# A change to a kernel

A Trainium2 kernel in Tile. Each change is traced through the code before it is run; then its result is given, and at the end why.

## The inputs

From the reference program:

~~~python
D_MODEL = 1024
BATCH = 1
SEQ = 256
DEPTH = 2
CHUNK = 64
Q_BLOCK = 128
NORM_EPS = 1e-6
NEG_INF = -1e30
N_EVEN = (DEPTH + 1) // 2
N_ODD = DEPTH // 2
RWKV_HEAD_DIM = 64
RWKV_WIDTH = D_MODEL // 2
RWKV_HEADS = RWKV_WIDTH // RWKV_HEAD_DIM
DECAY_LORA = 64
ICLR_LORA = 64
GATE_LORA = 160
RWKV_GN_EPS = 1e-5 * RWKV_HEAD_DIM
RWKV_SPLITS = (RWKV_WIDTH, 2 * RWKV_WIDTH, 3 * RWKV_WIDTH,
               3 * RWKV_WIDTH + DECAY_LORA, 3 * RWKV_WIDTH + DECAY_LORA + ICLR_LORA)
RWKV_COLS = 3 * RWKV_WIDTH + DECAY_LORA + ICLR_LORA + GATE_LORA
S5_WIDTH = D_MODEL - RWKV_WIDTH
S5_GROUP = 16
S5_GROUPS = S5_WIDTH // S5_GROUP
S5_STATE = 64
S5_DT_MIN = 1e-3
S5_DT_MAX = 1e-1
IN_COLS = RWKV_COLS + S5_WIDTH
MIX_WIDTH = RWKV_WIDTH + S5_WIDTH
DIFF_HEAD_DIM = 64
DIFF_V_DIM = 2 * DIFF_HEAD_DIM
DIFF_HEADS = D_MODEL // DIFF_V_DIM
DIFF_WIDTH = DIFF_HEADS * DIFF_V_DIM
MEM_LEN = 256
MEM_HEADS = 4
MEM_HEAD_DIM = D_MODEL // MEM_HEADS
D_FF = 2816
N_EXPERTS = 8
TOP_K = 2
~~~

## The kernel

This version passes the check below. Parts that the changes do not touch are left out, as marked.

~~~python
import math
from contextlib import ExitStack
import concourse.bass as bass
import concourse.tile as tile
from concourse import mybir
from concourse._compat import with_exitstack
F32 = mybir.dt.float32
F32R = mybir.dt.float32r
I32 = mybir.dt.int32
AF = mybir.ActivationFunctionType
ALU = mybir.AluOpType
AX = mybir.AxisListType
PSUM = bass.MemoryType.PSUM
D = 1024
T = 256
# ... lines 16 to 21 left out
MAGIC = 1.5 * 2 ** 23
GELU_C = math.sqrt(2.0 / math.pi)
# ... lines 24 to 36 left out
NCOLS = _at
def _layout(spec):
    d, at = {}, 0
    for name, n in spec:
        d[name] = (at, at + n)
        at += n
# ... lines 43 to 49 stand in the diff
    dbg = dbg or {}
    def pool(name, bufs, **kw):
        return ctx.enter_context(tc.tile_pool(name=name, bufs=bufs, **kw))
    const = pool("const", 1)
    sm = pool("sm", 3)
    W = {}
    def scoped(cx, name, bufs, **kw):
        return cx.enter_context(tc.tile_pool(name=name, bufs=bufs, reuse_waits="tile", **kw))
    def weight_pools(cx, raw, split, per=4):
        W["per"] = per
        W["raw"] = scoped(cx, "rawp", raw)
        W["spl"] = scoped(cx, "wp", split)
    ps_fl = pool("ps_fl", 2, space=PSUM)
    cst = const.tile([128, NCONST], F32, name="cst")
    cols = const.tile([128, NCOLS], F32, name="cols")
    def C(name):
        lo, hi = CONST[name]
        return cst[:, lo:hi]
    def col(name, i=0):
        lo, hi = COLS[name]
        return cols[:, lo + i:lo + i + 1]
    ident = C("ident")
    mhalf = const.tile([128, 32], F32, name="mhalf")
    nc.gpsimd.memset(mhalf, -0.5)
    def bcast_row(ap_row, n):
        return bass.AP(tensor=ap_row.tensor, offset=ap_row.offset, ap=[[0, 128], [1, n]])
    def chunks(src, nk=8, cw=512):
        per = W["per"]
        for r in range(0, nk, per):
            raw = W["raw"].tile([128, per * cw], F32, name="raw", tag="raw")
# ... lines 80 to 91 left out
        nc.tensor.matmul(out, lhsT=lt[1], rhs=r[0], start=False, stop=stop, **kw)
    def mm(out, lt, r, start=True, stop=True, **kw):
        nc.tensor.matmul(out, lhsT=lt, rhs=r, start=start, stop=stop, **kw)
    def rsqrt_small(dst, src, n, scale, eps, sm=sm):
# ... lines 96 to 105 stand in the diff
        return hn
    def transpose_split(src, dh, dl, c0, b, psp, tag, n=8):
        for g in range(0, n, 4):
            pt = psp.tile([128, 4, 128], F32, name="pt", tag=tag)
            for c in range(4):
                nc.tensor.transpose(pt[:, c], src[:, (g + c) * 128:(g + c + 1) * 128], ident)
            s = slice(c0 + g, c0 + g + 4)
            t = slice(b * 128, (b + 1) * 128)
            nc.scalar.activation(dh[:, s, t], pt, AF.Copy)
            nc.vector.tensor_tensor(dl[:, s, t], pt, dh[:, s, t], op=ALU.subtract)
# ... lines 116 to 127 stand in the diff
            p = [psp.tile([128, 512], F32, name="pm", tag=tag) for b in range(2)]
            for k, wh, wl in chunks(wsrc[n]):
                for b in range(2):
                    t = slice(b * 128, (b + 1) * 128)
                    mm3(p[b], (xt[0][:, k, t], xt[1][:, k, t]), (wh, wl), k == 0, k == 7)
            for b in range(2):
                evac(n, b, p[b])
    f2 = "p a b -> p (a b)"
    def bc(x, n):
        return x[:, None, :].to_broadcast([128, n, x.shape[1]])
    cright = ExitStack()
# ... lines 139 to 145 stand in the diff
    hk = scoped(cx, "hk", 1)
# ... lines 147 to 166 stand in the diff
    def feat_linear(src, groups, cw=512):
        for k, wh, wl in chunks(src, 8, cw):
            for p, m0, width, first in groups:
                mm3(p, (wh[:, m0:m0 + width], wl[:, m0:m0 + width]), (xt[0][:, k], xt[1][:, k]),
                    k == 0 and first, k == 7, skip_group_check=True)
    n16 = [0]
    def p16():
        n16[0] += 1
        return s5.tile([128, 16], F32, name=f"s5c{n16[0]}")
    def c16(name):
        lo, hi = COLS[name]
        return cols[:, lo:hi]
    gts, gstt, gtt = nc.gpsimd.tensor_scalar, nc.vector.scalar_tensor_tensor, nc.gpsimd.tensor_tensor
    rho, fr, fh, fl = [p16() for _ in range(4)]
# ... lines 181 to 187 stand in the diff
            n[0] += 1
            return sp.tile([128, 16], F32, name=f"s5t{n[0]}")
        dt, lr, th, tnh, nr, rr, sn_, cs_, cq, ra = [p16() for _ in range(10)]
        nc.gpsimd.memset(halfpi, math.pi / 2)
        nc.scalar.activation(dt, c16("log_dt"), AF.Exp)
        gtt(lr, c16("lam_re"), dt, op=ALU.mult)
        gtt(th, c16("lam_im"), dt, op=ALU.mult)
        nc.scalar.activation(rho, lr, AF.Exp)
        nc.scalar.activation(tnh, lr, AF.Tanh, scale=0.5)
        gts(nr, th, 1.0 / TWO_PI, MAGIC, op0=ALU.mult, op1=ALU.add)
        gts(nr, nr, MAGIC, None, op0=ALU.subtract)
# ... lines 199 to 202 left out
        gts(fh, fr, 1536.0, 1536.0, op0=ALU.add, op1=ALU.subtract)
# ... lines 204 to 208 left out
        nc.scalar.activation(cs_, rr, AF.Sin, scale=0.5)
        gtt(cq, cs_, cs_, op=ALU.mult)
# ... lines 211 to 214 left out
        gstt(e1, tnh, 2.0, den, op0=ALU.mult, op1=ALU.mult)
        gstt(mr, cq, 1.0, e1, op0=ALU.add, op1=ALU.mult)
        gtt(mr, mr, cq, op=ALU.add)
        gtt(mi, rho, sn_, op=ALU.mult)
        d2, cr, ci, tq = [p16() for _ in range(4)]
        lre, lim = c16("lam_re"), c16("lam_im")
        gtt(den, lre, lre, op=ALU.mult)
        gtt(d2, lim, lim, op=ALU.mult)
        gtt(den, den, d2, op=ALU.add)
        nc.vector.reciprocal(den, den)
        for dst, x, y_, op in ((cr, mr, mi, ALU.add), (ci, mi, mr, ALU.subtract)):
            gtt(dst, x, lre, op=ALU.mult)
            gtt(tq, y_, lim, op=ALU.mult)
# ... lines 228 to 234 stand in the diff
        b16 = lambda v: v[:, :, None].to_broadcast([128, 16, 16])
        gtt(x1, scw[:, 0], b16(cr), op=ALU.mult)
        gtt(x2, scw[:, 1], b16(ci), op=ALU.mult)
        for o in (0, 1):
            s = slice(o * 64, o * 64 + 64)
            gtt(cpad[s, 0, :, o * 16:o * 16 + 16], x1[s], x2[s], op=ALU.subtract)
        gtt(x1, scw[:, 0], b16(ci), op=ALU.mult)
        gtt(x2, scw[:, 1], b16(cr), op=ALU.mult)
        for o in (0, 1):
            s = slice(o * 64, o * 64 + 64)
# ... lines 245 to 253 stand in the diff
            nc.sync.dma_start(raw, src[:, r * 512:(r + 2) * 512])
            for j in range(2):
                wh = fwp.tile([128, 512], F32R, name="fwh", tag="fwh")
                wl = fwp.tile([128, 512], F32R, name="fwl", tag="fwl")
                rv = raw[:, j * 512:(j + 1) * 512]
                if gain is None:
                    nc.scalar.activation(wh, rv, AF.Copy)
                    nc.vector.tensor_tensor(wl, rv, wh, op=ALU.subtract)
                else:
                    g = col(gain, r + j)
                    nc.scalar.activation(wh, rv, AF.Copy, scale=g)
                    nc.vector.scalar_tensor_tensor(wl, rv, g, wh, op0=ALU.mult, op1=ALU.subtract)
                yield r + j, wh, wl
    kdr = [tc.dram_tile([4, 128, 512], F32, name=f"kdr{l}") for l in range(2)]
    vdr = [tc.dram_tile([4, 128, 512], F32, name=f"vdr{l}") for l in range(2)]
    mth = fkp.tile([128, 8, T], F32R, name="mth")
# ... lines 270 to 277 stand in the diff
                s1 = ss if i == 0 else smf.tile([128, 1], F32, name="ssb", tag="ssb")
                nc.scalar.activation(kx, mem[:, i * 512:(i + 1) * 512], AF.Square, accum_out=s1)
            nc.gpsimd.tensor_tensor(ss, ss, s1, op=ALU.add)
            rs = smf.tile([128, 1], F32, name="rs", tag="rs")
            rsqrt_small(rs, ss, 1, 1.0 / D, EPS, smf)
            nc.vector.tensor_scalar(mem, mem, rs, None, op0=ALU.mult)
            transpose_split(mem, mth, mtl, 0, b, ps_fl, "fl")
    def memory_kv(l):
# ... lines 286 to 289 left out
        for n in range(4):
# ... lines 291 to 295 left out
            for b in range(2):
# ... lines 297 to 305 left out
                rs = smf.tile([128, 2], F32, name="rsk", tag="ss2")
                rsqrt_small(rs, ss, 2, 1.0 / 256, EPS, smf)
                for j in range(2):
                    js = slice(j * 256, j * 256 + 256)
                    nc.scalar.activation(kx[:, js], p[b][:, js], AF.Copy, scale=rs[:, j:j + 1])
                pt = ps_fl.tile([128, 2, 2, 128], F32, name="ptf", tag="fl")
                for c in range(4):
                    nc.tensor.transpose(pt[:, c // 2, c % 2], kx[:, c * 128:(c + 1) * 128], ident)
                kx2 = fs2.tile([128, 2, 2, 128], F32, name="kx2", tag="kx")
# ... lines 315 to 336 stand in the diff
    bgc = COLS["b_glu"][0]
    nc.vector.tensor_scalar(hcol[:, 8:12], cols[:, bgc:bgc + 4], 0.5, None, op0=ALU.mult)
    rksel = rk.tile([128, 4, 2], F32, name="rksel")
    nc.gpsimd.memset(rksel, 0.0)
    rkc = COLS["r_k"][0]
# ... lines 342 to 347 stand in the diff
    feat_linear(a["hy_m"], ((p[0][:, 0:T], 0, 128, True), (p[0][:, T:], 128, 128, False),
                            (p[1][:32, 0:T], 256, 32, True)), 288)
    nc.scalar.activation(zm[:, 0:2, 1:], p[0].rearrange("p (a b) -> p a b", a=2), AF.Copy)
    nc.scalar.activation(zm[:32, 2, 1:], p[1][:32, 0:T], AF.Copy)
    def project(n):
        z = zp.tile([128, 4, T + 1], F32, name="z", tag="z")
        nc.gpsimd.memset(z[:, :, 0:1], 0.0)
        p = [ps_mm.tile([128, 2, T], F32, name="pm", tag="mm") for _ in range(2)]
        feat_linear(a["hy"][n], [(p[m // 2][:, m % 2], m * 128, 128, m % 2 == 0) for m in range(4)])
        for m2 in range(2):
            nc.scalar.activation(z[:, 2 * m2:2 * m2 + 2, 1:], p[m2], AF.Copy)
        return z
    def w4(name, tag="w4"):
        return wk.tile([128, 4, T], F32, name=name, tag=tag)
    def shift(z, mu, name):
        r = w4(name)
        nc.gpsimd.tensor_tensor(r, z[:, :, 0:T], z[:, :, 1:], op=ALU.subtract)
# ... lines 365 to 372 stand in the diff
        nc.vector.scalar_tensor_tensor(zr[:width, i], zr[:width, i], col(mu)[:width], zm[:width, i, 1:],
                                       op0=ALU.mult, op1=ALU.add)
    nc.scalar.activation(zr[0:64, 0], zr[0:64, 0], AF.Tanh)
    sg = rp.tile([128, 2, T], F32, name="sg")
    for i, width in ((1, 128), (2, 32)):
        nc.scalar.activation(sg[:width, i - 1], zr[:width, i], AF.Tanh, scale=0.5)
        nc.vector.tensor_scalar(sg[:width, i - 1], sg[:width, i - 1], 0.5, 0.5, op0=ALU.mult, op1=ALU.add)
    gt = rk.tile([128, 2, 512], F32, name="gt")
    for b in range(2):
        tb = slice(b * 128, (b + 1) * 128)
        pg = ps_mm.tile([128, 512], F32, name="pm", tag="mm")
# ... lines 384 to 388 left out
    for br, dst in ((0, lw), (1, av)):
        s = slice(br * 64, br * 64 + 64)
        for m2 in range(2):
            p = ps_mm.tile([128, 2, T], F32, name="pm", tag="mm")
# ... lines 393 to 395 left out
            for j in range(2):
                m = 2 * m2 + j
                nc.scalar.activation(dst[:, m], p[:, j], AF.Tanh, scale=0.5,
                                     bias=hcol[:, br * 4 + m:br * 4 + m + 1])
# ... lines 400 to 405 left out
    nc.vector.tensor_tensor_scan(cs.rearrange(f2), rst.rearrange(f2), lw.rearrange(f2), 0.0, op0=ALU.mult, op1=ALU.add)
# ... lines 407 to 412 left out
    nc.scalar.activation(en, cs, AF.Exp, scale=-1.0)
    k = shift(project(0), "mu_k", "k")
    kk = w4("kk")
    for m in range(4):
# ... lines 417 to 435 stand in the diff
        for j in range(2):
            mm(p[:, j], sel8[0:8, 2 * m2 + j], rst_)
        s = slice(2 * m2, 2 * m2 + 2)
        nc.vector.tensor_tensor(kk[:, s], kk[:, s], p, op=ALU.mult)
    bt = rk.tile([128, 4, T], F32, name="bt")
# ... lines 441 to 457 left out
        for p_ in range(4):
# ... lines 459 to 462 left out
    def tokmajor(src, name):
        d = rk.tile([128, 2, 512], F32, name=name)
        for b in range(2):
            p = ps_tr.tile([128, 4, 128], F32, name="pt", tag="tr")
            for m in range(4):
                nc.tensor.transpose(p[:, m], src[:, m, b * 128:(b + 1) * 128], ident)
            nc.scalar.activation(d[:, b], p.rearrange(f2), AF.Copy)
        return d
# ... lines 471 to 496 stand in the diff
    bd32 = H("bd32").rearrange("p (a c) -> p a c", a=4)
    bd64 = H("bd64").rearrange("p (a c) -> p a c", a=2)
    hs = lambda hd: slice(hd * 64, hd * 64 + 64)
    def head_matrices(b, q, xs0, os0):
# ... lines 501 to 507 stand in the diff
            hd = 4 * q + j
            p_, o = hd // 2, (hd % 2) * 64
            s = slice(o, o + 64)
            p = ps(4, 128)
            mm(p[:, 0], ar[s, p_, 0, tb], bt[s, p_, tb])
            mm(p[:, 1], bt[s, p_, tb], ar[s, p_, 1, tb])
            mm(p[:, 2:4], kt[s, p_, tb], ar[s, p_, :, tb])
# ... lines 515 to 517 left out
        for i, dst in ((0, xs0), (1, os0)):
# ... lines 519 to 521 left out
            nc.scalar.activation(dst[:, q * 256:(q + 1) * 256], p, AF.Copy)
        yield
        w, yd = H("eye32")[:, None, :].to_broadcast([128, 4, 32]), None
        for l in range(5):
# ... lines 526 to 560 stand in the diff
        for j in range(4):
            mm(p[:, j], yd[:, j], q64[:, j])
# ... lines 563 to 582 stand in the diff
        for c in range(2):
            step = 2 * b + c
# ... lines 585 to 611 stand in the diff
            step = 2 * b + c
            rows = slice(c * 64, c * 64 + 64)
            if step:
                for p_ in range(4):
                    mm(po[rows, p_ * 128:p_ * 128 + 128], ar[:, p_, 1, step * 64:step * 64 + 64], states[step][:, p_],
# ... lines 617 to 619 left out
        oc = os0
        nc.vector.tensor_tensor(oc, oc, po, op=ALU.add)
        st = sm.tile([128, 8], F32, name="st", tag="st8")
        nc.vector.tensor_reduce(st, g8(oc), axis=AX.X, op=ALU.add)
        nc.vector.tensor_scalar(st, st, 1.0 / 64, None, op0=ALU.mult)
        nc.vector.tensor_tensor(g8(oc), g8(oc), b8(st), op=ALU.subtract)
# ... lines 626 to 631 left out
        bv = u1.tile([128, 512], F32, name="bv", tag="bv")
        nc.gpsimd.tensor_tensor(g8(bv), g8(vtk[:, b]), b8(bon[:, b]), op=ALU.mult)
        nc.gpsimd.tensor_tensor(bv, bv, lnb, op=ALU.add)
        nc.vector.tensor_tensor(g8(oc), g8(oc), b8(rso), op=ALU.mult)
        nc.vector.tensor_tensor(oc, oc, lnw, op=ALU.mult)
        nc.vector.tensor_tensor(oc, oc, bv, op=ALU.add)
# ... lines 638 to 698 stand in the diff
                ms = slice(m * 128, m * 128 + 128)
                mm3(p[m // 2][:, m % 2], (wh[:, ms], wl[:, ms]), (gh[:, k], gl[:, k]),
                    k == 0 and m % 2 == 0, k == 3, skip_group_check=True)
        for m in range(4):
            t1 = s5w.tile([128, T], F32, name="t1", tag="ta")
            nc.scalar.activation(t1, p[m // 2][:, m % 2], AF.Tanh, scale=0.5, bias=hcol[:, 8 + m:9 + m])
            nc.vector.scalar_tensor_tensor(yb[:, m], t1, 1.0, yb[:, m], op0=ALU.add, op1=ALU.mult)
        nc.vector.tensor_scalar(yb, yb, 0.25, None, op0=ALU.mult)
        if "yb" in dbg:
            for m in range(4):
# ... lines 709 to 722 stand in the diff
        nc.vector.tensor_tensor(h[:, b, s], h[:, b, s], p, op=ALU.add)
    ep = lambda name, bufs: scoped(ce, name, bufs)
    ps_mm = pool("ps_mm2", 4, space=PSUM)
    ps_tr = pool("ps_tr2", 2, space=PSUM)
    weight_pools(ce, 3, 3)
    tok_linear((ymix_h, ymix_l), a["hy_out"], add_h, 2, ps_mm, "mm")
    cym.close()
    xtp = ep("xtp", 2)
    kvp = ep("kvp", 1)
    jp = ep("jp", 1)
# ... lines 733 to 735 left out
            for b in range(2):
                nc.sync.dma_start(dbg[name][b * 128:(b + 1) * 128, :], h[:, b])
    def cross_attention(l):
# ... lines 739 to 746 stand in the diff
            qx = aw.tile([128, 512], F32, name="qx", tag="kx")
            ss = sm.tile([128, 2], F32, name="ssq", tag="ss2")
            for j in range(2):
                js = slice(j * 256, j * 256 + 256)
                nc.scalar.activation(qx[:, js], p[:, js], AF.Square, accum_out=ss[:, j:j + 1])
            rs = sm.tile([128, 2], F32, name="rsq2", tag="rs2")
            rsqrt_small(rs, ss, 2, 1.0 / 256, EPS)
# ... lines 754 to 760 left out
            sc = ps_tr.tile([128, 2, T], F32, name="sc", tag="tr")
# ... lines 762 to 768 left out
            pr = aw.tile([128, 2, T], F32, name="pr", tag="pr0")
# ... lines 770 to 781 left out
            po = ps_tr.tile([128, 4, 128], F32, name="pt", tag="tr")
# ... lines 783 to 792 left out
    def dense_ffn():
        xt = norm_T(6, hb, xtp, jp, ps_tr)
        pd = [[ps_mm.tile([128, 512], F32, name="pm", tag="mm") for _ in range(2)] for _ in range(2)]
# ... lines 796 to 802 left out
        for i in range(11):
# ... lines 804 to 812 left out
            for m in range(2):
# ... lines 814 to 817 left out
                nc.vector.tensor_tensor(hl[:, m], sg, hh[:, m], op=ALU.subtract)
# ... lines 819 to 821 left out
        down(*prev)
        for b in range(2):
            for n in range(2):
# ... lines 825 to 831 stand in the diff
            nc.vector.tensor_tensor(lam[:, 2 * i], lam[:, 2 * i], lam[:, 2 * i + 1], op=ALU.mult)
            nc.vector.tensor_reduce(e2[:, i:i + 1], lam[:, 2 * i], axis=AX.X, op=ALU.add)
        nc.scalar.activation(e2, e2, AF.Exp)
        nlam = sm.tile([128, 1], F32, name="nlam", tag="nlam")
        nc.vector.tensor_tensor(nlam, e2[:, 1:2], e2[:, 0:1], op=ALU.subtract)
        nc.vector.tensor_scalar(nlam, nlam, -LAMBDA_INIT, None, op0=ALU.add)
        gg = sm.tile([128, 1], F32, name="ggd", tag="ggd")
        nc.vector.tensor_tensor(gg, col("dgq"), col("dgk"), op=ALU.mult)
# ... lines 840 to 846 stand in the diff
        vd = kvp.tile([128, 2, D], F32, name="vd", tag="vm")
        g8 = lambda x: x.rearrange("p (h v) -> p h v", h=8)
        def stats(p):
            sq = aw.tile([128, 512], F32, name="sqd", tag="kx")
            nc.scalar.activation(sq, p, AF.Square)
            ss = sm.tile([128, 8], F32, name="ss8", tag="ss8")
            nc.vector.tensor_reduce(ss, g8(sq), axis=AX.X, op=ALU.add)
            rs = sm.tile([128, 8], F32, name="rs8", tag="rs8")
            rsqrt_small(rs, ss, 8, 1.0 / 64, EPS)
            return rs
        def heads(n, b, p):
            rs = stats(p)
# ... lines 859 to 867 left out
            po = ps_mm.tile([128, 4, 128], F32, name="pod", tag="mm")
            hg = 512 // nk
            for j0 in range(0, 4, hg):
                lgs, sus = [], []
                for c in range(2):
                    rows = slice(c * 64, c * 64 + 64)
                    sc = ps_tr.tile([128, hg, nk], F32, name="scd", tag="tr")
# ... lines 875 to 907 left out
            on = aw.tile([128, 4, 128], F32, name="on", tag="kx")
# ... lines 909 to 920 left out
        def evac(n, b, p):
# ... lines 922 to 926 left out
            else:
                rs = stats(p)
# ... lines 929 to 947 left out
    raw_moe = ck.enter_context(tc.tile_pool(name="rawm", bufs=5, reuse_waits="tile", side="right"))
    cross_attention(1)
    dump("h1b")
    ce.close()
    cm = ExitStack()
    mp = lambda name, bufs: scoped(cm, name, bufs)
# ... lines 954 to 964 stand in the diff
    hnl = m1.tile([128, 2, D], F32R, name="hnl")
    sel = m1.tile([128, 2, 8], F32, name="sel")
    gate = m1.tile([128, 2, 8, 2], F32R, name="gate")
# ... lines 968 to 972 left out
    def route(b):
        hn = norm(hb[b], g, mx2)
# ... lines 975 to 988 left out
        t1, t2, dd, w12 = st("rm1", 1), st("rm2", 1), st("rdd", 1), st("rw", 2)
        v = nc.vector
        v.tensor_tensor(lg, lp_, br, op=ALU.add)
# ... lines 992 to 1001 left out
        v.tensor_tensor(t1, t1, t2, op=ALU.subtract)
        nc.scalar.activation(t1, t1, AF.Tanh, scale=0.5)
# ... lines 1004 to 1034 left out
    def gather(pr):
        gh = xg.tile([128, 8, 256], F32R, name="gh", tag="gh")
        gl = xg.tile([128, 8, 256], F32R, name="gl", tag="gl")
# ... lines 1038 to 1114 left out
    with tc.If(flag > 0):
        with ExitStack() as co:
            wo_ = co.enter_context(tc.tile_pool(name="ovw", bufs=3))
            o1p = co.enter_context(tc.tile_pool(name="ov1", bufs=1))
            for e in range(N_EXP):
# ... lines 1120 to 1125 left out
                xo = o1p.tile([128, 8, 128], F32, name="xo", tag="xo")
# ... lines 1127 to 1144 left out
                for s in range(7):
# ... lines 1146 to 1157 left out
                    ta = o1p.tile([128, 4, 128], F32, name="ta2", tag="ta2")
# ... lines 1159 to 1178 left out
def _constants():
# ... lines 1180 to 1189 left out
    c = fill(CONST, NCONST, {"ident": np.eye(128, dtype=f), "iota": np.tile(np.arange(T, dtype=f), (128, 1)),
                             "tri": (r < q).astype(f)})
# ... lines 1192 to 1197 left out
    for b in (1, 2, 4, 8, 16):
        lev.append(-((t // (2 * b) == r // (2 * b)) & (t // b % 2 == 1) & (r // b % 2 == 0)).astype(f))
    s8 = np.zeros((8, 4, 128), f)
    for p in range(4):
        s8[2 * p, p, :64] = 1
        s8[2 * p + 1, p, 64:] = 1
    hc = fill(HCONST, NHCONST, {
        "mask_n": np.concatenate([n32, off], 1), "mask_a": np.concatenate([incl, strict, incl], 1),
# ... lines 1206 to 1212 stand in the diff
    q, k = np.arange(T)[:, None], np.arange(T)[None, :]
    dist = np.abs(q - k).astype(np.float32)
    slopes = (2.0 ** (-8.0 * np.arange(1, 9) / 8)).astype(np.float32)
    bias = -slopes[:, None, None] * dist
    bias = np.where((k // 64) <= (q // 64), bias, np.float32(-1e30)).astype(np.float32)
    b0 = bias[:, 0:128, 0:128].transpose(1, 0, 2)
    b1 = bias[:, 128:256, :].transpose(1, 0, 2)
    return np.concatenate([b0, b1], 2).reshape(128, 8 * 384)
def _pack(inputs):
    import numpy as np
    I = {k: np.asarray(v) for k, v in inputs.items()}
# ... lines 1224 to 1233 left out
    hy = I["hy_w_in"][0]
# ... lines 1235 to 1238 left out
    cols = np.zeros((128, NCOLS), f)
# ... lines 1240 to 1270 left out
    for ri, n in enumerate(("s5_b_re", "s5_b_im")):
        bm = I[n][0].reshape(4, 4, 2, 64, 16)
# ... lines 1273 to 1307 left out
~~~

## The check

Each version is built for the chip and then run in the instruction-level simulator with its race detector on. The run must end, and the outputs must be finite and agree with the reference within bounds. A version can fail by a data race, a semaphore race, a deadlock, NaN or inf, wrong values, a read of memory that it has not written, or a refusal by the build. The simulator fills memory that was never written with NaN and refuses most reads of bytes that still belong to an earlier tile. Tile gives a tile its slot at its first write; tiles of one tag take their slots in the order in which the code first writes them, while other ready work may be reordered; a deadlock over slots is found when the kernel is built.

## Change 1, to the kernel above

~~~diff
--- before.py
+++ after.py
@@ -43,7 +43,7 @@
     return d, at
 CONST, NCONST = _layout((("ident", 128), ("iota", 256), ("tri", 128)))
 HCONST, NHCONST = _layout((("mask_n", 256), ("mask_a", 384), ("lev", 160), ("bd32", 128), ("bd64", 64),
-                           ("eye32", 32), ("bd", 128), ("sel2", 2), ("sel8", 512)))
+                           ("eye32", 32), ("bd", 128), ("sel48", 32), ("sel8", 512)))
 @with_exitstack
 def kernel_body(ctx: ExitStack, tc: tile.TileContext, a: dict, out: bass.AP, dbg=None):
     nc = tc.nc
@@ -96,10 +96,12 @@
         t = sm.tile([128, n], F32, name="rsq", tag="rsq")
         nc.gpsimd.tensor_scalar(t, src, scale, eps, op0=ALU.mult, op1=ALU.add)
         nc.gpsimd.tensor_tensor(dst, t, mhalf[:, :n], op=ALU.pow)
-    def norm(src, gain, jp):
+    def norm(src, gain, jp, inplace=False):
         hn = jp.tile([128, D], F32, name="hn", tag="hn")
         ss = sm.tile([128, 1], F32, name="ss", tag="ss")
         nc.scalar.activation(hn, src, AF.Square, accum_out=ss)
+        if inplace:
+            hn = src
         rs = sm.tile([128, 1], F32, name="rs", tag="rs")
         rsqrt_small(rs, ss, 1, 1.0 / D, EPS)
         nc.vector.scalar_tensor_tensor(hn, src, rs, gain, op0=ALU.mult, op1=ALU.mult)
@@ -116,12 +118,12 @@
     def new_xt(xtp):
         return (xtp.tile([128, 8, T], F32R, name="xh", tag="xh"),
                 xtp.tile([128, 8, T], F32R, name="xl", tag="xl"))
-    def norm_T(i, srcs, xtp, jp, psp):
+    def norm_T(i, srcs, xtp, jp, psp, inplace=False):
         g = jp.tile([128, D], F32, name="gain", tag="gain")
-        nc.scalar.dma_start(g, bcast_row(a["gains"][i:i + 1, :], D))
+        nc.sync.dma_start(g, bcast_row(a["gains"][i:i + 1, :], D))
         xh, xl = new_xt(xtp)
         for b in range(2):
-            transpose_split(norm(srcs[b], g, jp), xh, xl, 0, b, psp, "tr")
+            transpose_split(norm(srcs[b], g, jp, inplace), xh, xl, 0, b, psp, "tr")
         return xh, xl
     def tok_linear(xt, wsrc, evac, ntiles, psp, tag):
         for n in range(ntiles):
@@ -139,7 +141,6 @@
     fkp = scoped(cright, "fkp", 1, side="right")
     frw = scoped(cright, "frw", 2, side="right")
     fwp = scoped(cright, "fwp", 3, side="right")
-    fst = scoped(cright, "fst", 1, side="right")
     fs2 = scoped(cright, "fs2", 2, side="right")
     smf = scoped(cright, "smf", 2, side="right")
     cx = ExitStack()
@@ -147,20 +148,22 @@
     rk = scoped(cx, "rk", 1)
     s5 = scoped(cx, "s5", 1)
     ca = ExitStack()
-    ps_mm = scoped(ca, "ps_mm", 4, space=PSUM)
+    ps_s5 = scoped(cx, "ps_s5", 2, space=PSUM)
+    s5w = scoped(cx, "s5w", 2)
+    ps_mm = scoped(ca, "ps_mm", 2, space=PSUM)
     ps_tr = scoped(ca, "ps_tr", 2, space=PSUM)
-    weight_pools(ca, 4, 3, 2)
+    weight_pools(ca, 4, 2, 2)
     rp = scoped(ca, "rp", 1)
     cs_ = ExitStack()
     sp = scoped(cs_, "sp", 1)
     x0 = sp.tile([128, 2, D], F32, name="x0")
     for b in range(2):
         nc.sync.dma_start(x0[:, b], a["x"][b * 128:(b + 1) * 128, :])
-    nc.scalar.dma_start(cst, a["consts"])
-    xt = norm_T(0, [x0[:, b] for b in range(2)], rp, sp, ps_tr)
-    nc.scalar.dma_start(cols, a["cols"])
+    nc.sync.dma_start(cst, a["consts"])
+    xt = norm_T(0, [x0[:, b] for b in range(2)], rp, sp, ps_tr, True)
+    nc.sync.dma_start(cols, a["cols"])
     hcst = hk.tile([128, NHCONST], F32, name="hcst")
-    nc.scalar.dma_start(hcst, a["hconsts"])
+    nc.sync.dma_start(hcst, a["hconsts"])
     def H(name):
         lo, hi = HCONST[name]
         return hcst[:, lo:hi]
@@ -181,7 +184,7 @@
     halfpi = s5.tile([128, 1], F32, name="halfpi")
     cpad = s5.tile([128, 2, 16, 32], F32, name="cpad")
     sbw = s5.tile([128, 2, 4, 128], F32, name="sbw")
-    nc.scalar.dma_start(sbw, a["s5_b"])
+    nc.sync.dma_start(sbw, a["s5_b"])
     def s5_constants():
         n = [0]
         def p16():
@@ -228,7 +231,7 @@
             gtt(dst, dst, tq, op=op)
             gtt(dst, dst, den, op=ALU.mult)
         scw = sp.tile([128, 2, 16, 16], F32, name="scw")
-        nc.scalar.dma_start(scw, a["s5_c"])
+        nc.sync.dma_start(scw, a["s5_c"])
         nc.gpsimd.memset(cpad, 0.0)
         x1 = sp.tile([128, 16, 16], F32, name="s5x1")
         x2 = sp.tile([128, 16, 16], F32, name="s5x2")
@@ -245,9 +248,6 @@
             nc.vector.scalar_tensor_tensor(cpad[s, 1, :, o * 16:o * 16 + 16], x1[s], -1.0, x2[s],
                                            op0=ALU.mult, op1=ALU.subtract)
     s5_constants()
-    cs_.close()
-    zp = scoped(ca, "zp", 2)
-    wk = scoped(ca, "wk", 5)
     def fchunks(src, nk=8, gain=None):
         for r in range(0, nk, 2):
             raw = frw.tile([128, 1024], F32, name="fraw", tag="fraw")
@@ -270,8 +270,8 @@
     mtl = fkp.tile([128, 8, T], F32R, name="mtl")
     def memory_norm():
         for b in range(2):
-            mem = fst.tile([128, D], F32, name="mem", tag="mem")
-            nc.scalar.dma_start(mem, a["mem"][b * 128:(b + 1) * 128, :])
+            mem = sp.tile([128, D], F32, name="mem", tag="mem")
+            nc.sync.dma_start(mem, a["mem"][b * 128:(b + 1) * 128, :])
             ss = smf.tile([128, 1], F32, name="ss", tag="ss")
             for i in range(2):
                 kx = fs2.tile([128, 512], F32, name="kx", tag="kx")
@@ -315,22 +315,25 @@
                 for e in range(2):
                     nc.vector.tensor_scalar(kx2[:, :, e], pt[:, :, e], gg[:, e:e + 1], None, op0=ALU.mult)
                 nc.gpsimd.dma_start(kdr[l][2 * n + b], kx2.rearrange("p a b c -> p (a b c)"))
-    def low_priority(fn):
+    def low_priority(fn, by=100000):
         at = tc.cur_priority
-        tc.cur_priority = at + 100000
+        tc.cur_priority = at + by
         fn()
         tc.cur_priority = at
     def memory_work():
-        memory_norm()
         for l in range(2):
             memory_kv(l)
+    low_priority(memory_norm, 1000)
+    cs_.close()
+    zp = scoped(ca, "zp", 2)
+    wk = scoped(ca, "wk", 5)
     low_priority(memory_work)
     wlr = rp.tile([128, 512], F32, name="wlr")
-    nc.scalar.dma_start(wlr[0:64], a["w_up"])
-    nc.scalar.dma_start(wlr[64:128], a["a_up"])
+    nc.sync.dma_start(wlr[0:64], a["w_up"])
+    nc.sync.dma_start(wlr[64:128], a["a_up"])
     gup = rp.tile([128, 2, 512], F32, name="gup")
-    nc.scalar.dma_start(gup[:, 0], a["g_up"][0:128, :])
-    nc.scalar.dma_start(gup[0:32, 1], a["g_up"][128:160, :])
+    nc.sync.dma_start(gup[:, 0], a["g_up"][0:128, :])
+    nc.sync.dma_start(gup[0:32, 1], a["g_up"][128:160, :])
     hcol = rk.tile([128, 12], F32, name="hcol")
     w0c = COLS["w0"][0]
     nc.vector.tensor_scalar(hcol[:, 0:8], cols[:, w0c:w0c + 8], 0.5, None, op0=ALU.mult)
@@ -342,6 +345,58 @@
     for o in (0, 1):
         s = slice(o * 64, o * 64 + 64)
         nc.gpsimd.tensor_copy(rksel[s, :, o:o + 1], cols[s, rkc:rkc + 4, None])
+    uT = s5.tile([128, 4, T], F32, name="uT")
+    yb = uT
+    def s5_scan():
+        iota = C("iota")
+        for m in range(4):
+            py = ps_s5.tile([128, T], F32, name="py", tag="s5")
+            for q in range(4):
+                j = 4 * m + q
+                rows = slice(32 * q, 32 * q + 32)
+                ta = s5w.tile([128, T], F32, name="ta", tag="ta")
+                tb_ = s5w.tile([128, T], F32, name="tb", tag="tb")
+                sc = s5w.tile([128, 2, T], F32, name="scs", tag="scs")
+                jc = lambda v: v[:, j:j + 1]
+                nc.vector.tensor_scalar(ta, iota, jc(fr), MAGIC, op0=ALU.mult, op1=ALU.add)
+                nc.scalar.activation(tb_, iota, AF.Copy, scale=jc(fh))
+                gstt(tb_, ta, MAGIC, tb_, op0=ALU.subtract, op1=ALU.subtract)
+                gstt(ta, iota, jc(fl), tb_, op0=ALU.mult, op1=ALU.subtract)
+                nc.vector.tensor_scalar(ta, ta, 0.5, -0.5, op0=ALU.min, op1=ALU.max)
+                nc.scalar.activation(sc[:, 1], ta, AF.Sin, scale=6.283185)
+                nc.scalar.activation(tb_, ta, AF.Abs)
+                nc.scalar.activation(sc[:, 0], tb_, AF.Sin, scale=-6.283185, bias=halfpi)
+                pbu = ps_s5.tile([128, 2, T], F32, name="pbu", tag="s5")
+                for ri in range(2):
+                    mm(pbu[:, ri], sbw[rows, ri, m], uT[rows, m])
+                xc = s5w.tile([128, 2, T], F32, name="xc", tag="xc")
+                z = s5w.tile([128, 2, T], F32, name="zz", tag="zz")
+                bc2 = lambda v: v[:, None, :].to_broadcast([128, 2, T])
+                nc.vector.tensor_tensor(xc, pbu, bc2(sc[:, 0]), op=ALU.mult)
+                nc.vector.tensor_tensor(z, pbu, bc2(sc[:, 1]), op=ALU.mult)
+                gtt(xc[:, 0], xc[:, 0], z[:, 1], op=ALU.add)
+                gtt(xc[:, 1], xc[:, 1], z[:, 0], op=ALU.subtract)
+                for ri in range(2):
+                    nc.vector.tensor_tensor_scan(z[:, ri], jc(rho).to_broadcast([128, T]), xc[:, ri], 0.0,
+                                                 op0=ALU.mult, op1=ALU.add)
+                nc.vector.tensor_tensor(xc, z, bc2(sc[:, 0]), op=ALU.mult)
+                nc.vector.tensor_tensor(z, z, bc2(sc[:, 1]), op=ALU.mult)
+                gtt(xc[:, 0], xc[:, 0], z[:, 1], op=ALU.subtract)
+                gtt(xc[:, 1], xc[:, 1], z[:, 0], op=ALU.add)
+                for ri in range(2):
+                    mm(py[rows], cpad[:, ri, j], xc[:, ri], ri == 0, ri == 1)
+            nc.vector.scalar_tensor_tensor(yb[:, m], uT[:, m], col("s5_d", m), py, op0=ALU.mult, op1=ALU.add)
+            t1 = s5w.tile([128, T], F32, name="t1", tag="ta")
+            nc.scalar.activation(t1, yb[:, m], AF.Square)
+            nc.vector.tensor_scalar(t1, t1, 0.044715, 1.0, op0=ALU.mult, op1=ALU.add)
+            nc.vector.tensor_tensor(t1, t1, yb[:, m], op=ALU.mult)
+            nc.scalar.activation(t1, t1, AF.Tanh, scale=GELU_C)
+            nc.vector.scalar_tensor_tensor(yb[:, m], t1, 1.0, yb[:, m], op0=ALU.add, op1=ALU.mult)
+    p = [ps_mm.tile([128, 2, T], F32, name="pm", tag="mm") for _ in range(2)]
+    feat_linear(a["hy"][3], [(p[m // 2][:, m % 2], m * 128, 128, m % 2 == 0) for m in range(4)])
+    for m2 in range(2):
+        nc.scalar.activation(uT[:, 2 * m2:2 * m2 + 2], p[m2], AF.Copy)
+    low_priority(s5_scan, 50000)
     zm = rp.tile([128, 3, T + 1], F32, name="zm")
     nc.gpsimd.memset(zm[:, :, 0:1], 0.0)
     p = [ps_mm.tile([128, 512], F32, name="pm", tag="mm") for _ in range(2)]
@@ -365,8 +420,6 @@
         for m in range(4):
             nc.vector.scalar_tensor_tensor(r[:, m], r[:, m], col(mu, m), z[:, m, 1:], op0=ALU.mult, op1=ALU.add)
         return r
-    uT = s5.tile([128, 4, T], F32, name="uT")
-    yb = s5.tile([128, 4, T], F32, name="yb")
     zr = rp.tile([128, 3, T], F32, name="zr")
     for i, (mu, width) in enumerate((("mu_wa", 128), ("mu_g0", 128), ("mu_g1", 32))):
         nc.vector.tensor_tensor(zr[:width, i], zm[:width, i, 0:T], zm[:width, i, 1:], op=ALU.subtract)
@@ -417,19 +470,12 @@
         nc.vector.tensor_scalar(kk[:, m], k[:, m], col("k_k", m), None, op0=ALU.mult)
     sq = w4("sq")
     nc.scalar.activation(sq, kk, AF.Square)
-    pk = ps_tr.tile([128, 2, 8], F32, name="pk", tag="tr")
-    for b in range(2):
-        for p_ in range(4):
-            mm(pk[:, b, 2 * p_:2 * p_ + 2], sq[:, p_, b * 128:(b + 1) * 128], H("sel2"))
-    rs = rk.tile([128, 2, 8], F32, name="rs_kk")
-    t = sm.tile([128, 2, 8], F32, name="t_kk", tag="t_kk")
-    nc.vector.tensor_scalar(t, pk, 1e-24, None, op0=ALU.max)
-    nc.gpsimd.tensor_tensor(rs, t, mhalf[:, 0:16].rearrange("p (a b) -> p a b", a=2), op=ALU.pow)
-    pr = ps_tr.tile([128, 2, 128], F32, name="pr", tag="tr")
-    for b in range(2):
-        nc.tensor.transpose(pr[:8, b], rs[:, b], ident)
-    rst_ = rk.tile([8, T], F32, name="rst_")
-    nc.scalar.activation(rst_, pr[:8].rearrange(f2), AF.Copy)
+    pk = ps_tr.tile([8, T], F32, name="pk", tag="tr")
+    for p_ in range(4):
+        mm(pk, H("sel48")[:, p_ * 8:p_ * 8 + 8], sq[:, p_], p_ == 0, p_ == 3)
+    rst_ = rp.tile([8, T], F32, name="rst_")
+    nc.vector.tensor_scalar(rst_, pk, 1e-24, None, op0=ALU.max)
+    nc.gpsimd.tensor_tensor(rst_, rst_, mhalf[:8, 0:1].to_broadcast([8, T]), op=ALU.pow)
     sel8 = H("sel8").rearrange("p (a b) -> p a b", a=4)
     for m2 in range(2):
         p = ps_mm.tile([128, 2, T], F32, name="pm", tag="mm")
@@ -471,26 +517,21 @@
     vtk = tokmajor(v, "vtk")
     ktk = tokmajor(kt, "ktk")
     btk = tokmajor(bt, "btk")
-    p = [ps_mm.tile([128, 2, T], F32, name="pm", tag="mm") for _ in range(2)]
-    feat_linear(a["hy"][3], [(p[m // 2][:, m % 2], m * 128, 128, m % 2 == 0) for m in range(4)])
-    for m2 in range(2):
-        nc.scalar.activation(uT[:, 2 * m2:2 * m2 + 2], p[m2], AF.Copy)
     ca.close()
     cym = ExitStack()
     ymp = scoped(cym, "ymp", 1, side="right")
     ymix_h, ymix_l = new_xt(ymp)
-    ps_bm = scoped(cx, "ps_bm", 2, space=PSUM)
-    ps_rc = scoped(cx, "ps_rc", 2, space=PSUM)
-    ps_s5 = scoped(cx, "ps_s5", 2, space=PSUM)
+    ps_bm = scoped(cx, "ps_bm", 4, space=PSUM)
     un = scoped(cx, "un", 2)
+    u2 = scoped(cx, "u2", 2)
+    rs2 = scoped(cx, "rs2", 2)
     rb = scoped(cx, "rb", 1)
     u4 = scoped(cx, "u4", 4)
     u1 = scoped(cx, "u1", 1)
-    s5w = scoped(cx, "s5w", 2)
     lnw = rb.tile([128, 512], F32, name="lnw")
-    nc.scalar.dma_start(lnw, bcast_row(a["ln"][0:1, :], 512))
+    nc.sync.dma_start(lnw, bcast_row(a["ln"][0:1, :], 512))
     lnb = rb.tile([128, 512], F32, name="lnb")
-    nc.scalar.dma_start(lnb, bcast_row(a["ln"][1:2, :], 512))
+    nc.sync.dma_start(lnb, bcast_row(a["ln"][1:2, :], 512))
     lev = H("lev").rearrange("p (l c) -> p l c", l=5)
     mask_n = H("mask_n").rearrange("p (a c) -> p a c", a=2)
     mask_a = H("mask_a").rearrange("p (a c) -> p a c", a=3)
@@ -501,7 +542,7 @@
         tb = slice(b * 128, (b + 1) * 128)
         def ps(*shape):
             return ps_bm.tile([128, *shape], F32, name="pm", tag="bm")
-        n2 = un.tile([128, 4, 2, 128], F32, name="n2", tag="n2")
+        n2 = u4.tile([128, 4, 2, 128], F32, name="n2", tag="n2")
         arb = u4.tile([128, 4, 128], F32, name="arb", tag="arb")
         a2 = u1.tile([128, 4, 2, 128], F32, name="a2", tag="a2")
         for j in range(4):
@@ -526,35 +567,33 @@
             p = ps(4, 32)
             for j in range(4):
                 mm(p[:, j], n2[:, j, 0], w[:, j])
-            qq = un.tile([128, 4, 32], F32, name="qq", tag="qq")
+            qq = u4.tile([128, 4, 32], F32, name="qq", tag="qq")
             nc.vector.tensor_tensor(qq, p, bc(lev[:, l], 4), op=ALU.mult)
             yield
-            w2 = u4.tile([128, 4, 32], F32, name="w2", tag="w2")
             if l:
                 p = ps(4, 32)
                 for j in range(4):
                     mm(p[:, j], yd[:, j], qq[:, j])
-                nc.vector.tensor_tensor(w2, w, p, op=ALU.add)
+                nc.vector.tensor_tensor(w, w, p, op=ALU.add)
             else:
-                nc.vector.tensor_tensor(w2, w, qq, op=ALU.add)
-            w = w2
+                w0_, w = w, u4.tile([128, 4, 32], F32, name="w2", tag="w2")
+                nc.vector.tensor_tensor(w, w0_, qq, op=ALU.add)
             wd = un.tile([128, 4, 4, 32], F32, name="wd", tag="wd")
             nc.vector.tensor_tensor(wd, w[:, :, None, :].to_broadcast([128, 4, 4, 32]),
                                     bd32[:, None].to_broadcast([128, 4, 4, 32]), op=ALU.mult)
-            yield
             p = ps(4, 128)
             for j in range(4):
                 nc.tensor.transpose(p[:, j], wd[:, j].rearrange(f2), ident)
-            yd = un.tile([128, 4, 128], F32, name="yd", tag="yd")
+            yd = u4.tile([128, 4, 128], F32, name="yd", tag="yd")
             nc.scalar.activation(yd, p, AF.Copy)
             yield
-        w64 = un.tile([128, 4, 2, 32], F32, name="w64", tag="w64")
+        w64 = u4.tile([128, 4, 2, 32], F32, name="w64", tag="w64")
         nc.vector.tensor_tensor(w64, w[:, :, None, :].to_broadcast([128, 4, 2, 32]),
                                 bd64[:, None].to_broadcast([128, 4, 2, 32]), op=ALU.mult)
         p = ps(4, 64)
         for j in range(4):
             mm(p[:, j], n2[:, j, 1], w64[:, j].rearrange(f2))
-        q64 = u1.tile([128, 4, 64], F32, name="q64", tag="q64")
+        q64 = u2.tile([128, 4, 64], F32, name="q64", tag="q64")
         nc.scalar.activation(q64, p, AF.Copy, scale=-1.0)
         yield
         p = ps(4, 64)
@@ -563,20 +602,19 @@
         yt = u4.tile([128, 4, 64], F32, name="yt", tag="yt")
         nc.vector.tensor_tensor(yt, w64.rearrange("p a b c -> p a (b c)"), p, op=ALU.add)
         return arb, yt
-    def block_matrices(b):
-        xs0 = un.tile([128, 512], F32, name="xs0", tag="xs0")
-        os0 = un.tile([128, 512], F32, name="os0", tag="os0")
-        gens = [head_matrices(b, q, xs0, os0) for q in range(2)]
+    def all_matrices():
+        xo = [[u2.tile([128, 512], F32, name=n, tag=n) for n in ("xs0", "os0")] for _ in range(2)]
+        gens = {(b, q): head_matrices(b, q, *xo[b]) for b in range(2) for q in range(2)}
         res = {}
-        while len(res) < 2:
-            for q, g in enumerate(gens):
-                if q not in res:
+        while len(res) < 4:
+            for k, g in gens.items():
+                if k not in res:
                     try:
                         next(g)
                     except StopIteration as e:
-                        res[q] = e.value
-        return [res[q][0] for q in range(2)], [res[q][1] for q in range(2)], xs0, os0
-    states = [None] + [rb.tile([128, 4, 128], F32, name=f"S{i}") for i in range(1, 4)]
+                        res[k] = e.value
+        return [([res[b, q][0] for q in range(2)], [res[b, q][1] for q in range(2)], *xo[b]) for b in range(2)]
+    states = [None] * 4
     def block_recurrence(b, arbs, yts, xs0, os0):
         tb = slice(b * 128, (b + 1) * 128)
         us = u1.tile([128, 512], F32, name="us", tag="us")
@@ -585,27 +623,28 @@
             rows = slice(c * 64, c * 64 + 64)
             tcs = slice(step * 64, step * 64 + 64)
             if step:
-                px = ps_rc.tile([128, 512], F32, name="pm", tag="rc")
+                px = ps_bm.tile([128, 512], F32, name="pm", tag="bm")
                 for p_ in range(4):
                     mm(px[rows, p_ * 128:p_ * 128 + 128], ar[:, p_, 0, tcs], states[step][:, p_])
                 nc.vector.tensor_tensor(xs0[rows], xs0[rows], px[rows], op=ALU.add)
-            pu = ps_rc.tile([128, 512], F32, name="pm", tag="rc")
+            pu = ps_bm.tile([128, 512], F32, name="pm", tag="bm")
             for hd in range(8):
                 mm(pu[rows, hs(hd)], yts[hd // 4][rows, hd % 4], xs0[rows, hs(hd)])
             nc.scalar.activation(us[rows], pu[rows], AF.Copy, scale=-1.0)
             if step < 3:
-                pS = ps_rc.tile([128, 4, 128], F32, name="pm", tag="rc")
+                pS = ps_bm.tile([128, 4, 128], F32, name="pm", tag="bm")
                 for p_ in range(4):
                     ps_ = slice(p_ * 128, p_ * 128 + 128)
                     mm(pS[:, p_], ktk[rows, b, ps_], vtk[rows, b, ps_], start=True, stop=False)
                     mm(pS[:, p_], btk[rows, b, ps_], us[rows, ps_], start=False, stop=True)
-                sn, so = states[step + 1], states[step]
+                sn, so = rs2.tile([128, 4, 128], F32, name="S", tag="S"), states[step]
+                states[step + 1] = sn
                 for p_ in range(4):
                     dc = ec[:, p_, step, 64:65]
                     nc.vector.scalar_tensor_tensor(sn[:, p_], pS[:, p_], dc, H("bd"), op0=ALU.mult, op1=ALU.mult)
                     if step:
                         nc.vector.scalar_tensor_tensor(sn[:, p_], so[:, p_], dc, sn[:, p_], op0=ALU.mult, op1=ALU.add)
-        po = ps_rc.tile([128, 512], F32, name="pm", tag="rc")
+        po = ps_bm.tile([128, 512], F32, name="pm", tag="bm")
         for hd in range(8):
             mm(po[:, hs(hd)], arbs[hd // 4][:, hd % 4], us[:, hs(hd)], start=hd == 0, stop=False, skip_group_check=True)
         for c in range(2):
@@ -638,61 +677,13 @@
         nc.vector.tensor_tensor(oc, oc, gt[:, b], op=ALU.mult)
         if "ya" in dbg:
             nc.sync.dma_start(dbg["ya"][tb, :], oc)
-        transpose_split(oc, ymix_h, ymix_l, 0, b, ps_rc, "rc", n=4)
-    for b in range(2):
-        block_recurrence(b, *block_matrices(b))
-    def s5_scan():
-        iota = C("iota")
-        for m in range(4):
-            py = ps_s5.tile([128, T], F32, name="py", tag="s5")
-            for q in range(4):
-                j = 4 * m + q
-                rows = slice(32 * q, 32 * q + 32)
-                ta = s5w.tile([128, T], F32, name="ta", tag="ta")
-                tb_ = s5w.tile([128, T], F32, name="tb", tag="tb")
-                sc = s5w.tile([128, 2, T], F32, name="scs", tag="scs")
-                jc = lambda v: v[:, j:j + 1]
-                nc.vector.tensor_scalar(ta, iota, jc(fr), MAGIC, op0=ALU.mult, op1=ALU.add)
-                nc.scalar.activation(tb_, iota, AF.Copy, scale=jc(fh))
-                gstt(tb_, ta, MAGIC, tb_, op0=ALU.subtract, op1=ALU.subtract)
-                gstt(ta, iota, jc(fl), tb_, op0=ALU.mult, op1=ALU.subtract)
-                nc.vector.tensor_scalar(ta, ta, 0.5, -0.5, op0=ALU.min, op1=ALU.max)
-                nc.scalar.activation(sc[:, 1], ta, AF.Sin, scale=6.283185)
-                nc.scalar.activation(tb_, ta, AF.Abs)
-                nc.scalar.activation(sc[:, 0], tb_, AF.Sin, scale=-6.283185, bias=halfpi)
-                pbu = ps_s5.tile([128, 2, T], F32, name="pbu", tag="s5")
-                for ri in range(2):
-                    mm(pbu[:, ri], sbw[rows, ri, m], uT[rows, m])
-                xc = s5w.tile([128, 2, T], F32, name="xc", tag="xc")
-                xs_ = s5w.tile([128, 2, T], F32, name="xs_", tag="xs_")
-                bc2 = lambda v: v[:, None, :].to_broadcast([128, 2, T])
-                nc.vector.tensor_tensor(xc, pbu, bc2(sc[:, 0]), op=ALU.mult)
-                nc.vector.tensor_tensor(xs_, pbu, bc2(sc[:, 1]), op=ALU.mult)
-                zi = s5w.tile([128, 2, T], F32, name="zi", tag="zi")
-                gtt(zi[:, 0], xc[:, 0], xs_[:, 1], op=ALU.add)
-                gtt(zi[:, 1], xc[:, 1], xs_[:, 0], op=ALU.subtract)
-                z = s5w.tile([128, 2, T], F32, name="zz", tag="zi")
-                for ri in range(2):
-                    nc.vector.tensor_tensor_scan(z[:, ri], jc(rho).to_broadcast([128, T]), zi[:, ri], 0.0,
-                                                 op0=ALU.mult, op1=ALU.add)
-                nc.vector.tensor_tensor(xc, z, bc2(sc[:, 0]), op=ALU.mult)
-                nc.vector.tensor_tensor(xs_, z, bc2(sc[:, 1]), op=ALU.mult)
-                gtt(zi[:, 0], xc[:, 0], xs_[:, 1], op=ALU.subtract)
-                gtt(zi[:, 1], xs_[:, 0], xc[:, 1], op=ALU.add)
-                for ri in range(2):
-                    mm(py[rows], cpad[:, ri, j], zi[:, ri], ri == 0, ri == 1)
-            nc.vector.scalar_tensor_tensor(yb[:, m], uT[:, m], col("s5_d", m), py, op0=ALU.mult, op1=ALU.add)
-            t1 = s5w.tile([128, T], F32, name="t1", tag="ta")
-            nc.scalar.activation(t1, yb[:, m], AF.Square)
-            nc.vector.tensor_scalar(t1, t1, 0.044715, 1.0, op0=ALU.mult, op1=ALU.add)
-            nc.vector.tensor_tensor(t1, t1, yb[:, m], op=ALU.mult)
-            nc.scalar.activation(t1, t1, AF.Tanh, scale=GELU_C)
-            nc.vector.scalar_tensor_tensor(yb[:, m], t1, 1.0, yb[:, m], op0=ALU.add, op1=ALU.mult)
+        transpose_split(oc, ymix_h, ymix_l, 0, b, ps_bm, "bm", n=4)
+    for b, m in enumerate(all_matrices()):
+        block_recurrence(b, *m)
+    def s5_gate():
         gh, gl = ymix_h[:, 4:8], ymix_l[:, 4:8]
         nc.scalar.activation(gh, yb, AF.Copy, scale=0.5)
         nc.vector.scalar_tensor_tensor(gl, yb, 0.5, gh, op0=ALU.mult, op1=ALU.subtract)
-    def s5_gate():
-        gh, gl = ymix_h[:, 4:8], ymix_l[:, 4:8]
         p = [ps_s5.tile([128, 2, T], F32, name="pm", tag="s5") for _ in range(2)]
         for k, wh, wl in fchunks(a["w_glu"], 4):
             for m in range(4):
@@ -709,14 +700,13 @@
                 nc.sync.dma_start(dbg["yb"].rearrange("t (m c) -> m c t", c=128)[m], yb[:, m])
         nc.scalar.activation(ymix_h[:, 4:8], yb, AF.Copy)
         nc.vector.tensor_tensor(ymix_l[:, 4:8], yb, ymix_h[:, 4:8], op=ALU.subtract)
-    s5_scan()
     s5_gate()
     cx.close()
     ce = ExitStack()
     hp = ctx.enter_context(tc.tile_pool(name="hp", bufs=1, reuse_waits="tile"))
     h = hp.tile([128, 2, D], F32, name="h")
     for b in range(2):
-        nc.scalar.dma_start(h[:, b], a["x"][b * 128:(b + 1) * 128, :])
+        nc.sync.dma_start(h[:, b], a["x"][b * 128:(b + 1) * 128, :])
     hb = [h[:, b] for b in range(2)]
     def add_h(n, b, p):
         s = slice(n * 512, (n + 1) * 512)
@@ -739,8 +729,8 @@
         kT = kvp.tile([128, 2, 2, 4, 128], F32, name="kT", tag="kT")
         vm = kvp.tile([128, 2, D], F32, name="vm", tag="vm")
         for i in range(4):
-            nc.scalar.dma_start(kT[:, i // 2, i % 2].rearrange(f2), kdr[l][i])
-            nc.scalar.dma_start(vm[:, i // 2, (i % 2) * 512:(i % 2 + 1) * 512], vdr[l][i])
+            nc.sync.dma_start(kT[:, i // 2, i % 2].rearrange(f2), kdr[l][i])
+            nc.sync.dma_start(vm[:, i // 2, (i % 2) * 512:(i % 2 + 1) * 512], vdr[l][i])
         xt = norm_T(2 + l, hb, xtp, jp, ps_tr)
         ot = new_xt(xtp)
         def evac(n, b, p):
@@ -825,7 +815,7 @@
                 add_h(n, b, pd[b][n])
     def diff_attention():
         lam = memp.tile([128, 4, 64], F32, name="lam", tag="lam")
-        nc.scalar.dma_start(lam.rearrange("p a b -> p (a b)"),
+        nc.sync.dma_start(lam.rearrange("p a b -> p (a b)"),
                             bass.AP(tensor=a["lam"].tensor, offset=a["lam"].offset, ap=[[0, 128], [1, 256]]))
         e2 = sm.tile([128, 2], F32, name="e2", tag="e2")
         for i in range(2):
@@ -840,7 +830,7 @@
         gs = sm.tile([128, 1], F32, name="gsd", tag="gsd")
         nc.vector.tensor_scalar(gs, col("dsub"), 1.0 - LAMBDA_INIT, None, op0=ALU.mult)
         ali = memp.tile([128, 8, 384], F32, name="ali", tag="ali")
-        nc.scalar.dma_start(ali.rearrange("p a b -> p (a b)"), a["alibi"])
+        nc.sync.dma_start(ali.rearrange("p a b -> p (a b)"), a["alibi"])
         xt = norm_T(1, hb, xtp, jp, ps_tr)
         ot = new_xt(xtp)
         kT = kvp.tile([128, 8, T], F32, name="kTd", tag="kT")
@@ -954,11 +944,11 @@
     m1 = mp("m1", 1)
     mx2 = mp("mx2", 2)
     g = m1.tile([128, D], F32, name="gain7")
-    nc.scalar.dma_start(g, bcast_row(a["gains"][7:8, :], D))
+    nc.sync.dma_start(g, bcast_row(a["gains"][7:8, :], D))
     wr = m1.tile([128, 8, 8], F32, name="wr")
-    nc.scalar.dma_start(wr, a["w_router"])
+    nc.sync.dma_start(wr, a["w_router"])
     br = m1.tile([128, 8], F32, name="br")
-    nc.scalar.dma_start(br, bcast_row(a["b_router"][0:1, :], 8))
+    nc.sync.dma_start(br, bcast_row(a["b_router"][0:1, :], 8))
     iota8 = C("iota")[:, 0:8]
     iota128 = C("iota")[:, 0:128]
     hnh = m1.tile([128, 2, D], F32R, name="hnh")
@@ -1206,7 +1196,7 @@
         "lev": np.concatenate(lev, 1), "bd32": (r // 32 == q // 32).astype(f),
         "bd64": (r // 32 % 2 == np.arange(64)[None, :] // 32).astype(f),
         "eye32": (r % 32 == np.arange(32)[None, :]).astype(f), "bd": chunk.astype(f),
-        "sel2": np.stack([i < 64, i >= 64], 1).astype(f), "sel8": s8.reshape(8, 512)})
+        "sel48": np.stack([(i // 64 + 2 * p == e) for p in range(4) for e in range(8)], 1).astype(f), "sel8": s8.reshape(8, 512)})
     return c, hc
 def _alibi():
     import numpy as np
~~~

### Trace

1. Hunks in order.
 - `sel2` (2 columns) becomes `sel48` (32 columns).
 - `norm` and `norm_T` gain `inplace`; DMAs move from the scalar to the sync queue throughout.
 - `fst` goes; `mem` moves to `sp`.
 - `ps_s5` (2) and `s5w` (2) open early in `cx`; `ps_mm` 4→2; split weights 3→2.
 - `cs_.close()`, `zp` and `wk` move behind `memory_norm`, which runs at +1000.
 - The `hy[3]` projection and `s5_scan` (+50000) move ahead of `zm`; `yb = uT`; tags `xs_` and `zi` fold into `xc` and `zz`.
 - The `kk` norm is computed as `pk [8, T]`.
 - `ps_bm` (4) replaces `ps_bm`+`ps_rc`; `n2`, `qq`, `yd`, `w64` go to `u4`, `q64` and `xs0`/`os0` to `u2`; `w` updates in place.
 - Four generators interleave; `states` rotate in `rs2` (2); the `gh`/`gl` split moves into `s5_gate`.

2. `sel48`: column 8p+e is 1 where `i // 64 + 2*p == e`. For p=0, partitions 0-63 give column 0 and 64-127 column 1; for p=3, columns 6 and 7. The 32 stacked columns match the layout. `mm(pk, H("sel48")[:, p_*8:p_*8+8], sq[:, p_], p_ == 0, p_ == 3)` has K=128, M=8, N=256, and sums four contributions into an [8,256] result, 1 KiB of one bank. Row 2p+o is the squared norm of head 2p+o. `s8[2 * p, p, :64]` and `s8[2 * p + 1, p, 64:]` spread these rows back in the same order.

3. Is the pow legal and defined? VectorE moves `pk` to SBUF with a max of 1e-24, so the base is positive and the result at most 1e12. GpSimd then reads only SBUF: `rst_` and `mhalf[:8, 0:1]`, memset to -0.5. The Trainium skill bars GpSimd from PSUM, and no PSUM operand appears. The old transposes and `rs_kk` have no printed reader left.

4. `inplace`: Square reads `src` and writes the scratch `hn`; then `hn = src`, and one VectorE instruction computes src*rs*gain element by element onto itself. `rs` comes from `ss`, so the write follows the Square by data. Is x still needed raw? The residual `h` is loaded again from `a["x"]`. Closed.

5. PSUM banks. In `ca`: ps_fl 2 + ps_s5 2 + ps_mm 2 + ps_tr 2 = 8. After `ca.close()`: 2+2+4 = 8. After `cx.close()`: 2+4+2 = 8. `ps_s5` opens before the `ca` pools, so closing `ca` leaves a proper stack.

6. `ps_mm` with two slots: `feat_linear` for `hy[3]` holds p[0] and p[1] over k=0..7, then both are copied out; `zm` takes the same two afterwards, and `project` also two. The `m2` loops hold one at a time. No printed stage needs a third. Lines 441-457 are left out.

7. `mem` in `sp`: does closing `cs_` lose its bytes? `memory_norm` is traced before `cs_.close()`, so its accesses are known when `zp` and `wk` take the space; the pools wait per tile. Could z wait on `mem` while `mem` waits on z? `memory_norm` needs `ident`, `fs2`, `smf`, `ps_fl` and `fkp`, none supplied by z or w4. A low priority delays it but does not block it. b=1 reuses the slot after b=0's transposes.

8. S5 arithmetic. First rotation: xc=bu·cos, z=bu·sin; xc0+=z1, xc1-=z0, as before. Scans write z[ri] from xc[ri], after z's old reads. Second: xc=z·cos, then z=z·sin in place; xc0-=z1; xc1+=z0, equal to the old sum. Both columns of xc are complete before `mm(py[rows], ...)`.

9. `yb = uT`: for m=0, q=0..3 read `uT[rows, 0]`; only then is `yb[:, 0]` written from uT and py. m=1 reads column 1, still raw; m=3 likewise. uT is filled by the two copies ahead of the scan. `halfpi`, `cpad`, `sbw`, `rho` and the fr parts are all filled by `s5_constants` or its DMA before.

10. `s5` slots: pbu(q0) is written first, py second; pbu(q1) waits for the rotation reads of q0. After m=0, pbu of m=1 takes the other slot while py waits only for the `yb` write. The gate's two accumulators follow once py(3) and the last pbu are read, and they depend on `yb` anyway. `ta`, `tb`, `scs`, `xc`, `zz` are at two slots, each trip holding one.

11. Four generators. Before the first yield each takes one `n2` and one `arb` (4 slots each) and an `a2` (1 slot) whose printed place is before that yield; lines 515-521, which hold its uses, are partly left out. `xs0` and `os0`: two tiles, two slots. Level 0: `qq` 4, `w2` 4, `yd` 4. Level 1, generator 0: a fifth `qq` reuses the one consumed at level 0; the fifth `yd` comes after `mm(p[:, j], yd[:, j], qq[:, j])` has read the first. `wd` is written and transposed with no yield between, so two slots serve. At level 4 the pattern is identical, and yd stays held, four in all.

12. `q64` has two slots, yet four are written before generator 0's reader comes in code order. Does it lock? Generator 2's ScalarE copy waits for generator 0's q64 to be free, holding its p; generator 3 holds another p. Of four bm slots, two are left for the final p of generators 0 and 1. Their matmuls on TensorE need yd and q64 of generators 0 and 1, ready; their evacuation is on VectorE into `yt` (4 slots). Neither sits behind the blocked ScalarE copy. They run, q64 is freed, generators 2 and 3 continue. No cycle.

13. In-place `w`: at l=1 the product n2·w has been read into qq before w+=p; `wd` of level 0 was transposed earlier. At l=0, `w0_, w = w, u4.tile(...)` keeps eye32 as the source. `w64` reads the final w.

14. `S` with two slots: S1 at step 0; S2 at step 1 reads S1. Block 0's po then reads states[1]. S3 at step 2 takes S1's slot, whose last reader is that po; S2 remains for the S3 update and po of block 1. S3 is read at step 3. The list holds the right tile each time. px, pu, pS and po never need more than four bm slots, and only written `rows` are read.

15. Space: added before `zp`/`wk` are s5w 16 KiB and mem 4 KiB; `fst` 4, `yb` 4 and a third split slot go. The total cannot be formed, since `chunks` and lines 441-457 are left out. Later, `n2` adds 8 KiB, `yd` 4, `xs0`/`os0` 4, while the state tiles and `rc` shrink. Nothing printed shows an overflow.

16. `s5_gate` now computes gh and gl itself, from a `yb` finished by the scan, into `ymix` opened earlier; its writes of `yb` and then `ymix_h[:, 4:8]` follow the matmul reads. Weight slots `fraw`/`fwh` come after `memory_kv`, which needs nothing from the gate.

17. Forecast: no fault survives. The riskiest new access is the third `q64` write, closed by two free bm slots and the VectorE evacuation in step 12. What remains is the unseen space total.

Verdict before the run: it passes the check (chance of passing: 84 in 100).

### Result

The version passed the check.

## Why change 1 passed

A near version deadlocked:

~~~text
DeadlockException: Deadlock detected!
Tile bv_3365 (needed by I-3366, InstTensorTensor from kernel.py::673) is waiting for a slot of tag 'bv' (without tag= or offset=, a tile's tag is its name) of pool 'u1' (bufs=1); all of that tag's slots are held by bv_3270.
Tile w64_3148 (needed by I-3149, InstTensorTensor from kernel.py::592) is waiting for a slot of tag 'w64' (without tag= or offset=, a tile's tag is its name) of pool 'un' (bufs=3); all of that tag's slots are held by w64_3121, w64_3130, w64_3139.
[cut]
~~~

From that version to this one:

~~~diff
--- before.py
+++ after.py
@@ -523,5 +523,5 @@
     ymix_h, ymix_l = new_xt(ymp)
     ps_bm = scoped(cx, "ps_bm", 4, space=PSUM)
-    un = scoped(cx, "un", 3)
+    un = scoped(cx, "un", 2)
     u2 = scoped(cx, "u2", 2)
     rs2 = scoped(cx, "rs2", 2)
@@ -568,5 +568,5 @@
             for j in range(4):
                 mm(p[:, j], n2[:, j, 0], w[:, j])
-            qq = un.tile([128, 4, 32], F32, name="qq", tag="qq")
+            qq = u4.tile([128, 4, 32], F32, name="qq", tag="qq")
             nc.vector.tensor_tensor(qq, p, bc(lev[:, l], 4), op=ALU.mult)
             yield
@@ -582,12 +582,11 @@
             nc.vector.tensor_tensor(wd, w[:, :, None, :].to_broadcast([128, 4, 4, 32]),
                                     bd32[:, None].to_broadcast([128, 4, 4, 32]), op=ALU.mult)
-            yield
             p = ps(4, 128)
             for j in range(4):
                 nc.tensor.transpose(p[:, j], wd[:, j].rearrange(f2), ident)
-            yd = un.tile([128, 4, 128], F32, name="yd", tag="yd")
+            yd = u4.tile([128, 4, 128], F32, name="yd", tag="yd")
             nc.scalar.activation(yd, p, AF.Copy)
             yield
-        w64 = un.tile([128, 4, 2, 32], F32, name="w64", tag="w64")
+        w64 = u4.tile([128, 4, 2, 32], F32, name="w64", tag="w64")
         nc.vector.tensor_tensor(w64, w[:, :, None, :].to_broadcast([128, 4, 2, 32]),
                                 bd64[:, None].to_broadcast([128, 4, 2, 32]), op=ALU.mult)
~~~

The easiest place to break was the interleaving in `all_matrices`. Four generators reach `w64` in one round, and each `w64` lives past the `yield` until the `yt` add.

The deciding rule is the one stated under the check: tiles of one tag get their slots in code order. The near version had `w64` in `un` with `bufs=3`. Its message shows `w64_3148` waiting while `w64_3121`, `w64_3130` and `w64_3139` hold every slot.

From the code, the likely cycle is this. The first `w64` is freed only by generator 0's `yt` add, whose `p` has tag "bm". Generator 3's `p` of the `n2[:, j, 1]` product comes earlier in that tag and reads the fourth `w64`, so neither can proceed. The `bv_3365` line is likely downstream: `bv_3270` is freed only once block 0's `oc` is ready, and that needs the `yt` tiles.

The passing version writes `w64 = u4.tile(...)`, four slots for four generators. `q64` has only two slots in `u2`, but its blocked third write does not hold back the first write of any `p` tile that precedes generator 0's final product in tag "bm": generators 2 and 3 hold two of the four bm slots. The final products of generators 0 and 1 take the other two and release `q64`. `qq` and `yd` also moved to `u4`; the message shown does not blame them.

On a chip. No chip run of this version is shown, and a pass in the simulator leaves that open.

The trace in hindsight. Step 12 decided it, with the counts of step 11: the `q64` walk over four bm slots is right. The trace never counted `w64`, four tiles held across a `yield`, which is the tag that locked in the near version; steps 1 and 13 only name it.

Step 15 is false in "`xs0`/`os0` 4": they had two slots each in `un` and have two each in `u2`, so growth is 0. It is also false in "`rc` shrink": bm 2 plus rc 2 became bm 4, the same four PSUM banks. It leaves out `qq` +1 KiB, `w64` +2 KiB and `q64` +1 KiB.

Steps 6, 11 and 15 leaned on left-out lines. The pass settles the space total, the `a2` slot and the unseen uses of `ps_mm`.

To carry over. When generators are interleaved over shared pools, count for each tag the tiles alive across a `yield` against its slots; where slots are fewer, check whether the releasing instruction needs a PSUM tile that comes later in its tag than one the blocked tile must feed.
